# A change to a kernel

A Trainium2 kernel in Tile. Each change is traced through the code before it is run; then its result is given, and at the end why.

## The inputs

From the reference program:

~~~python
D_MODEL = 1024
BATCH = 1
SEQ = 256
DEPTH = 1
MLA_HEADS = 8
MLA_Q_RANK = 384
MLA_KV_RANK = 256
MLA_NOPE = 64
MLA_ROPE = 32
MLA_V = 64
ROPE_BASE = 10000.0
DIFF_HEADS = 4
DIFF_D = 64
IN_SPLITS = (MLA_Q_RANK, MLA_KV_RANK, MLA_ROPE,
             2 * DIFF_HEADS * DIFF_D, 2 * DIFF_HEADS * DIFF_D, DIFF_HEADS * 2 * DIFF_D)
IN_WIDTH = sum(IN_SPLITS)
IN_OFFSETS = tuple(int(v) for v in np.cumsum(IN_SPLITS)[:-1])
REL_BUCKETS = 32
REL_MAX_DIST = 128
MEM_LEN = 256
MEM_HEADS = 4
MEM_HEAD_DIM = D_MODEL // MEM_HEADS
D_FF = 2816
Q_BLOCK = 128
ALPHA = (2.0 * DEPTH) ** 0.25
BETA = (8.0 * DEPTH) ** -0.25
LN_EPS = 1e-5
RMS_EPS = 1e-6
DEPTH_2 = 2
HEAD_DIM = 64
N_HEADS = D_MODEL // HEAD_DIM
HEADS_A = (N_HEADS * 3) // 8
HEADS_B = N_HEADS // 4
HEADS_C = N_HEADS - HEADS_A - HEADS_B
D_A = HEADS_A * HEAD_DIM
D_B = HEADS_B * HEAD_DIM
D_C = HEADS_C * HEAD_DIM
D_MIX = D_A + D_B + D_C
D_PROJ = 2 * D_A + 2 * D_B + 3 * D_C
CONV_A_WIDTH = 31
CONV_C_WIDTH = 3
def setup_inputs(seed=0):
    out = dict(first_inputs(seed))
    for name, value in second_inputs(seed + 1).items():
        if name != "x":
            out[name + "_2"] = value
    for name, value in third_inputs(seed + 2).items():
        if name != "x":
            out[name + "_3"] = value
    return out
def setup_inputs(seed=0):
    import zlib
    import numpy as np
    out = dict(_drawn_inputs(seed))
    spreads = {}
    factors = {'q_norm_g': 8.0,
     'kv_norm_g': 8.0,
     'lam_q1': 3.017,
     'lam_k1': 4.56,
     'lam_q2': 2.973,
     'lam_k2': 4.108,
     'diff_norm_g': 3.338,
     'b_gate': 4.084,
     'norm1_g_3': 8.0,
     'q_norm_g_3': 8.0,
     'k_norm_g_3': 8.0,
     'conv_b_3': 8.0,
     'd_skip_3': 200.0,
     'ssd_norm_g_3': 8.0,
     'norm2_g_3': 8.0,
     'w_peer_q_3': 3.755,
     'peer_keys1_3': 3.769,
     'peer_keys2_3': 3.819,
     'peer_u_3': 4.098,
     'peer_v_3': 3.735}
    for name, (base, spread) in spreads.items():
        noise = np.random.default_rng([zlib.crc32(name.encode()), seed]).standard_normal(out[name].shape)
        drawn = base * np.exp(spread * noise) if base else spread * noise
        out[name] = __import__('jax').numpy.asarray(drawn.astype(out[name].dtype))
    for name, factor in factors.items():
        out[name] = (out[name] * factor).astype(out[name].dtype)
    return out
~~~

## The kernel

This version passes the check below. Parts that the changes do not touch are left out, as marked.

~~~python
import math
from contextlib import ExitStack
import numpy as np
import concourse.bass as bass
from concourse import mybir
F32 = mybir.dt.float32
F32R = mybir.dt.float32r
BF16 = mybir.dt.bfloat16
U32 = mybir.dt.uint32
AF = mybir.ActivationFunctionType
OP = mybir.AluOpType
AX = mybir.AxisListType
PSUM = bass.MemoryType.PSUM
# ... lines 14 to 24 stand in the diff
    def take(self, k=1):
        yield lambda: self.n >= k
        self.n -= k
    def put(self, k=1):
        self.n += k
class XT:
    def __init__(self, hi, lo, ready=False):
        self.p = hi, lo
        self.ev = [Event(), Event()]
        self.out = [Event(), Event()]
        if ready:
            for e in self.ev:
                e.t = 0.0
    def __getitem__(self, i):
        return self.p[i]
    def at(self, k, s=slice(None)):
        return self.p[0][:, k, s], self.p[1][:, k, s]
class LayerNorm:
    def __init__(self, K, xs, i, a, eps, T=True):
        self.K, self.xs, self.i, self.a, self.eps, self.T = K, xs, i, a, eps, T
        self.ys, self.xT = [], None
    def load(self):
        K = self.K
# ... lines 48 to 50 left out
        K, nc = self.K, self.K.nc
# ... lines 52 to 70 left out
class Gated:
    def __init__(self, K, ya):
        self.K, self.ya, self.xT = K, ya, None
    def load(self):
        pass
    def fin(self, t, acc):
        for n in range(2):
            y = self.ya[t][:, n * 512:n * 512 + 512]
            self.K.nc.vector.tensor_tensor(y, y, acc[n], op=OP.mult)
class LayerNormRms(LayerNorm):
    def __init__(self, K, xs, i, a, eps, row):
        super().__init__(K, xs, i, a, eps, False)
        self.row = row
# ... lines 84 to 91 left out
class RmsNorm:
    def __init__(self, K, xs, row, half=False, final=None, last=False, spill=None):
        self.K, self.xs, self.row, self.half, self.final, self.last, self.spill = K, xs, row, half, final, last, spill
    def load(self):
        K = self.K
# ... lines 97 to 99 left out
    def fin(self, t, acc):
        K, x = self.K, self.xs[t]
# ... lines 102 to 116 left out
        if self.spill is not None:
            K.nc.sync.dma_start(self.spill[ts(t)], x)
        K.rms_to_T(x, t, self.g, self.xT, lat)
class Kern:
# ... lines 121 to 128 stand in the diff
        if isinstance(w, (int, float)):
            return [self.now + w]
# ... lines 131 to 142 left out
    def spawn(self, gen, wait=None):
        self.tasks.append([self.cond(wait), gen])
# ... lines 145 to 160 left out
    def mm(self, out, a, b, start, stop):
        n = 1
        for s in b.shape[1:]:
            n *= s
        if b.dtype == F32:
            n = 4 * max(n, 256)
        elif b.dtype == F32R and n < 256:
            n *= 4
        self.now += max(n, 64) / 2.4
        self.nc.tensor.matmul(out, a, b, start=start, stop=stop)
    def tp(self, out, a, ident=None):
        self.now += 107
        self.nc.tensor.transpose(out, a, self.ident if ident is None else ident)
    def done(self, ev, lat):
        ev.t = self.now + lat
    def pool(self, ctx, name, bufs, **kw):
        return ctx.enter_context(self.tc.tile_pool(name=name, bufs=bufs, **kw))
    def open_base(self, ctx):
        self.const = self.pool(ctx, "const", 1)
        self.sm = self.pool(ctx, "sm", 2)
# ... lines 181 to 186 left out
        nc.gpsimd.affine_select(out=self.ident, in_=self.ident, compare_op=OP.not_equal, fill=1.0, base=0,
                                pattern=[[-1, 128]], channel_multiplier=1)
        self.c3 = 238
        self.nhalf = self.const.tile([128, 32], F32, name="nhalf")
        nc.vector.memset(self.nhalf, -0.5)
    def open_weights(self, ctx, raw=3, hi=4, lo=4):
        self.wr = self.pool(ctx, "wr", raw)
        self.wh = self.pool(ctx, "wh", hi)
        self.wl = self.pool(ctx, "wl", lo)
        self.base = self.wh, self.wl
        self.rings = [self.base]
    def more_weights(self, ctx, n, share=False):
        w = self.pool(ctx, "w2h", n), self.pool(ctx, "w2l", n)
        if share:
            self.rings = [self.base, w]
            ctx.callback(setattr, self, "rings", [self.base])
        return w
    def bank(self, shape):
        return self.ps.tile(shape, F32, name="w", tag="w")
    def t(self, shape, tag, pool=None, dt=F32, **kw):
# ... lines 207 to 212 stand in the diff
            self.rings = self.rings[1:] + [pool]
        wh, wl = pool
        eng = eng or self.one
        raw = self.wr.tile([128, 2048], F32, name="wraw", tag="wraw")
# ... lines 217 to 221 left out
            h = wh.tile([128, 1024], F32R, name="whi", tag="whi")
# ... lines 223 to 227 left out
        def get(k, c0=0, c1=cb):
            h, l = parts[k // kk]
# ... lines 230 to 235 stand in the diff
        self.mm(out, a[0], b[0], False, stop)
    def hl(self, src, hi, lo, eng=None):
        self.nc.scalar.activation(hi, src, AF.Copy)
        (eng or self.nc.vector).tensor_tensor(lo, src, hi.bitcast(F32), op=OP.subtract)
    def fm256(self, xT, w, kt=8, ncol=2):
# ... lines 241 to 246 left out
    def tm_w(self, name, nb, kt=8, kg=4, cb=512, lead=(), pool=None):
        return [self.W(self.A[name][lead + (g, nb)], kg, cb, pool) for g in range(kt // kg)]
    def tm_t(self, xT, ws, t, kt=8, cb=512):
        p = self.bank([128, 512])
        kg = kt // len(ws)
        for k in range(kt):
            self.mm3(p[:, :cb], xT.at(k, ts(t)), ws[k // kg](k % kg), k == 0, k == kt - 1)
        return p
# ... lines 255 to 257 left out
        src = self.A["rows"]
        self.nc.sync.dma_start(g, bass.AP(tensor=src.tensor, offset=src.offset + i * 1024, ap=[[0, 128], [1, n]]))
# ... lines 260 to 274 left out
    def new_xT(self, last=False):
# ... lines 276 to 279 left out
    def to_T(self, h, n, t, xT, k0=0):
# ... lines 281 to 305 left out
    def rms_to_T(self, x, t, g, xT, lat):
        rs = self.rms_rs(x)
        h = self.t([128, 1024], "hn", self.big)
        for j in range(2):
# ... lines 310 to 321 stand in the diff
        def weights(f, pool=None, eng=None):
            return [self.W(A[n][lead + (0, f)], 8, 256, pool, eng) for n in (n1, n3)]
# ... lines 324 to 331 left out
        def turn(h, t, hT):
            self.to_T(h, 2, t, hT)
# ... lines 334 to 340 stand in the diff
            for f in range(TM):
                if f == len(ws):
# ... lines 343 to 350 left out
        def up(f):
# ... lines 352 to 361 left out
            for e in h.ev:
# ... lines 363 to 381 stand in the diff
                    nxt.fin(t, acc[t])
# ... lines 383 to 393 left out
        sm = self.t([128, 16], "smx")
# ... lines 395 to 401 left out
    def scores4(self, t, nk, pool, mm, evac, halves=False):
# ... lines 403 to 419 left out
        for i, src in enumerate((P0[:, :128], P1[:, :128], P1[:, 128:256])):
# ... lines 421 to 427 left out
    def block1(self):
        nc, A = self.nc, self.A
        xT = self.new_xT()
        self.load_T(A["xT"], xT)
        xs = [self.t([128, 1024], f"x{t}", self.xp) for t in range(2)]
        def late():
            for t in range(2):
                nc.sync.dma_start(xs[t], A["x"][ts(t)])
            nc.sync.dma_start(self.cols, A["cols"])
# ... lines 437 to 454 stand in the diff
        self.nc.sync.dma_start(raw, src)
        r = raw.rearrange("p (k c) -> p k c", k=8)
        for j in range(2):
            s = (slice(None), slice(4 * j, 4 * j + 4))
# ... lines 459 to 477 stand in the diff
            gd = self.bcast(9, 128, "gd", m1)
# ... lines 479 to 485 stand in the diff
                sq = self.t([128, 1024], "sq", self.big, BF16, bufs=1)
                ms = self.t([128, 2], "ms2")
                nc.scalar.activation(sq[:, :384], ca[t][:, :384], AF.Square, scale=1.0, accum_out=ms[:, 0:1])
                nc.scalar.activation(sq[:, 384:640], ca[t][:, 384:640], AF.Square, accum_out=ms[:, 1:2])
                r1 = self.rstd(ms[:, 0:1], 1, 1.0 / 384, 1e-6)
                r2 = self.rstd(ms[:, 1:2], 1, 1.0 / 256, 1e-6, "rt")
                cn = ca[t]
                nc.vector.scalar_tensor_tensor(cn[:, :384], ca[t][:, :384], r1[:, :1], gq[:, :384],
                                               op0=OP.mult, op1=OP.mult)
                nc.vector.scalar_tensor_tensor(cn[:, 384:640], ca[t][:, 384:640], r2[:, :1], gq[:, 384:],
                                               op0=OP.mult, op1=OP.mult)
# ... lines 497 to 511 stand in the diff
                w = self.W(A["w_in_qk"][0, c], 8, 256)
                p = yield from self.fm256(xT, w)
                dst = (qd if c < 2 else kd)[:, 2 * (c % 2):2 * (c % 2) + 2]
                nc.scalar.activation(dst, p, AF.Copy)
            vd = [m1.tile([128, 512], F32, name=f"vd{t}") for t in range(2)]
            ws = self.tm_w("w_in_v", 0)
# ... lines 518 to 521 left out
            qT = m1.tile([96, 8, 256], F32, name="qT")
# ... lines 523 to 563 left out
            for j in range(2):
                w = self.W(A["w_kv_b"][0, j], 2, 512)
                for t in range(2):
                    p = self.bank([128, 4, 128])
                    pf = p.rearrange("p h d -> p (h d)")
# ... lines 569 to 573 left out
                    if j == 1:
                        self.spawn(turn(kt[t], kT, t), 1500)
# ... lines 576 to 581 stand in the diff
            def latent_attn(g):
                P = []
                for t in range(2):
                    nk = 128 * (t + 1)
                    mk = mask[:, 256 - nk:256]
                    def score(p, h):
                        self.mm(p, qT[:, 4 * g + h, ts(t)], kT[:, 4 * g + h, :nk], True, True)
# ... lines 589 to 608 left out
                def score(p, h):
                    b = slice(64 * (h % 2), 64 * (h % 2) + 64)
                    j = 2 * g + h // 2
                    self.mm(p, qd[b, j, ts(t)], kd[b, j, :nk], True, True)
# ... lines 613 to 673 left out
            for cb in range(2):
# ... lines 675 to 677 left out
                for i, w, src in ((1, wd, odT), (0, wm, oT)):
                    yield src.ev
                    for f in range(4):
                        for k in range(4):
                            self.mm3(ps[f][:, i], w(k, f * 128, f * 128 + 128), src.at(k), k == 0, k == 3)
                        if i == 0:
# ... lines 684 to 687 left out
                            nc.vector.tensor_tensor(a[:, 0], a[:, 0], a[:, 1], op=OP.add)
                            self.hl(a[:, 0], mixT[0][:, j], mixT[1][:, j])
# ... lines 690 to 696 stand in the diff
        q = []
# ... lines 698 to 705 left out
        Ssem.put(2)
        pv(2)
        yield
        pv(3)
# ... lines 710 to 720 stand in the diff
                    for kp, w in zip(grp, ws):
                        for b in range(2):
                            k = 2 * kp + b
                            self.mm3(acc[t][n], xT.at(k, ts(t)), w(b, n * 512, n * 512 + 512), k == 0, k == 7)
                        yield
                if grp[-1] == 3:
                    if t and nxt.xT:
# ... lines 728 to 752 stand in the diff
        large = 16 + (np.log(nf / np.float32(16)) / np.float32(math.log(8.0)) * np.float32(16)).astype(np.int32)
        bucket = np.where(n < 16, n, np.minimum(large, 31))
        for b in range(32):
            d = np.nonzero(bucket == b)[0]
# ... lines 757 to 771 stand in the diff
        qT = mp.tile([128, 8, 256], F32, name="mqT")
        kT = mp.tile([128, 8, 256], F32, name="mkT")
        for name, src, dst in (("mem_w_k", mT, kT), ("mem_w_q", xT, qT)):
# ... lines 775 to 780 left out
        oT = self.new_xT()
        P, ready = [None, None], [Event(), Event()]
        def attn(t):
            def score(p, h):
                for j in range(2):
                    self.mm(p, qT[:, 2 * h + j, ts(t)], kT[:, 2 * h + j], j == 0, j == 1)
# ... lines 787 to 822 left out
                out(h - 1)
# ... lines 824 to 838 stand in the diff
        nc, A = self.nc, self.A
        c0 = 16 + l * 111
        col = lambda i, j=None: self.cols[:, c0 + i:c0 + (i + 1 if j is None else j)]
        with ExitStack() as ctx:
            m = self.pool(ctx, "mx", 1)
            m2 = self.pool(ctx, "mx2", 2)
            wx = self.more_weights(ctx, 6, True)
            mixT = self.new_xT()
            eb, ec, ea = ([Event(), Event()] for _ in range(3))
            ws = m.tile([128, 4, 128], F32, name="ws")
# ... lines 849 to 854 left out
            def spatial(t, pb):
# ... lines 856 to 867 left out
                for h in range(4):
                    c = slice(h * 64, h * 64 + 64)
                    nc.vector.scalar_tensor_tensor(o[:, c], p[:, h], bs[:, h:h + 1], u[:, c], op0=OP.add, op1=OP.mult)
                yield 2500
# ... lines 872 to 881 stand in the diff
            left = Sem(0)
            ge = (nc.gpsimd,)
            def taps(j):
                for k in range(31):
                    wk = col(31 * j + k)
                    src = av[:, j, k:k + 256]
# ... lines 888 to 894 left out
            def norm_a(t):
# ... lines 896 to 907 left out
                for j in range(3):
                    nc.scalar.activation(y[:, j], p[:, j], AF.Silu, scale=col(96 + j), bias=col(99 + j))
# ... lines 910 to 916 stand in the diff
                hv = self.t([128, 256], "hv", m2)
                nc.scalar.activation(th, p[:, 1], AF.Tanh, scale=0.5)
                nc.scalar.activation(hv, p[:, 0], AF.Copy, scale=0.5)
                nc.vector.scalar_tensor_tensor(av[:, j, 30:], th, 1.0, hv, op0=OP.add, op1=OP.mult)
# ... lines 921 to 926 stand in the diff
                w = self.W(A["w_in_cx_2"][l, 0, j], 8, 256, eng=ge)
# ... lines 928 to 945 left out
            nxt.load()
# ... lines 947 to 952 stand in the diff
                            yield (ea if k < 3 else eb if k < 5 else ec)[t]
                            self.mm3(acc[t][n], mixT.at(k, ts(t)), w(0, n * 512, n * 512 + 512), k == 3, k == 2)
# ... lines 955 to 959 left out
    def block3(self, xs, xT):
        nc, A = self.nc, self.A
        xd = self.tc.dram_tile([256, 1024], F32, name="xres")
        with ExitStack() as ctx:
            p3 = self.pool(ctx, "p3", 1)
            ya = [p3.tile([128, 1024], F32, name=f"ya{t}") for t in range(2)]
# ... lines 966 to 974 stand in the diff
                    c = slice(n * 512, n * 512 + 512)
                    nc.vector.tensor_tensor(mixed[t][:, c], mixed[t][:, c], acc[t][n], op=OP.mult)
# ... lines 977 to 981 left out
    def gates3(self, name, xT, dst):
        nc = self.nc
        for n in range(2):
            c = slice(n * 512, n * 512 + 512)
            ws = self.tm_w(name, n)
# ... lines 987 to 991 left out
    def moba(self, xT, ctx, p3, ya):
        nc, A = self.nc, self.A
        a1 = self.pool(ctx, "ma", 1)
        a2 = self.pool(ctx, "mb", 2)
        self.more_weights(ctx, 4, True)
        S3, X3, pv1, left = Sem(3), Sem(3), Sem(1), Sem(0)
        dist = a1.tile([128, 256], F32, name="dist")
        nc.gpsimd.iota(dist, pattern=[[-1, 256]], base=128, channel_multiplier=1,
                       allow_small_or_imprecise_dtypes=True)
        nc.gpsimd.affine_select(out=dist, in_=dist, compare_op=OP.is_ge, fill=-NEG, base=128,
                                pattern=[[-1, 256]], channel_multiplier=1)
        oT = self.new_xT()
# ... lines 1004 to 1019 left out
        def attn(hf, g, qT, kT, v):
# ... lines 1021 to 1023 left out
                def score(p, h):
                    b = slice(64 * (h % 2), 64 * (h % 2) + 64)
                    j = 2 * g + h // 2
                    self.mm(p, qT[b, j, ts(t)], kT[b, j, :nk], True, True)
# ... lines 1028 to 1039 left out
            yield from self.causal_out(P, lambda h: (v[0][:, 4 * g + h], v[1][:, 4 * g + h]), oT, 4 * hf + 2 * g, S3, pv1)
            left.put()
        for hf in range(2):
            dst = [self.t([128, 4, 256], n + "T", a2) for n in "qk"]
            evs = [Event() for _ in range(4)]
            ws = [self.tm_w("w_in_q_3", hf), self.tm_w("w_in_k_3", hf)]
            for t in range(2):
                yield xT.ev[t]
                for i in range(2):
                    yield from X3.take()
                    p = self.tm_t(xT, ws[i], t)
# ... lines 1051 to 1068 left out
        nc, A = self.nc, self.A
# ... lines 1070 to 1072 left out
        sc = p3.tile([32, 3], F32, name="dtsc")
# ... lines 1074 to 1114 left out
        nc, A = self.nc, self.A
# ... lines 1116 to 1121 left out
        c3 = self.c3
# ... lines 1123 to 1131 left out
        acc = [[None, None], [None, None]]
        room, mroom, oroom, left = Sem(3), Sem(1), Sem(1), Sem(0)
# ... lines 1134 to 1245 left out
    def peer(self, xT, xd, out):
        nc, A = self.nc, self.A
        with ExitStack() as ctx:
            self.open_weights(ctx, 2, 3, 3)
            pk = self.pool(ctx, "pk", 1)
            i2T = pk.tile([128, 256], F32, name="i2T")
            i1T = pk.tile([128, 256], BF16, name="i1T")
            gws = pk.tile([128, 256, 3], BF16, name="gws")
            io = pk.tile([128, 128], BF16, name="io")
# ... lines 1255 to 1262 stand in the diff
                        for k in range(k0, k0 + 4):
                            self.mm3(ps[b], w(k, b * 128, b * 128 + 128), xT.at(k), k == 0, k == 7)
                    yield
                for b in range(2):
# ... lines 1267 to 1281 stand in the diff
                t0 = 4 * q
                B = self.t([128, 4, 128], "B", oh, BF16, bufs=3)
# ... lines 1284 to 1346 left out
            for t in range(2):
                for n in range(2):
# ... lines 1349 to 1374 stand in the diff
        nc.vector.max_index(idx[:, 0:8], val[:, 0:8], src)
# ... lines 1376 to 1439 stand in the diff
        with ExitStack() as ctx:
# ... lines 1441 to 1459 left out
def pack(W, kg, cb):
    K, N = W.shape
    return np.ascontiguousarray(W.reshape(K // (128 * kg), kg, 128, N // cb, cb).transpose(0, 3, 2, 1, 4)
                                ).reshape(K // (128 * kg), N // cb, 128, kg * cb)
def layout(i):
    i = {k: np.asarray(v) for k, v in i.items()}
    f = np.float32
    A = {}
# ... lines 1468 to 1471 left out
    for n in ("ffn1", "ffn2"):
        A[n + "_w1"] = pack(i[n + "_w1"][0], 8, 256)
# ... lines 1474 to 1480 stand in the diff
    A["w_kv_b"] = pack(i["w_kv_b"][0], 2, 512)
    A["w_gate"] = pack(i["w_gate"][0], 8, 256)
# ... lines 1483 to 1496 left out
    rows = np.zeros((32, 1024), f)
    put = [i["ln1_g"][0], i["ln1_b"][0], i["ln2_g"][0], i["ln2_b"][0], i["ln3_g"][0], i["ln3_b"][0],
           i["ln4_g"][0], i["ln4_b"][0], np.concatenate([i["q_norm_g"][0], i["kv_norm_g"][0]]), i["diff_norm_g"][0]]
# ... lines 1500 to 1545 left out
        A[n] = pack(i[n][0], 2, 1024)
    A["w_peer_q_3"] = pack(i["w_peer_q_3"][0], 8, 256)
    keys = np.stack([i["peer_keys1_3"][0], i["peer_keys2_3"][0]], 1)
# ... lines 1549 to 1560 left out
    A = {k: nc.dram_tensor("in_" + k, v.shape, mybir.dt.from_np(v.dtype), kind="ExternalInput").ap()
         for k, v in arrays.items()}
# ... lines 1563 to 1567 left out
~~~

## The check

Each version is built for the chip and then run in the instruction-level simulator with its race detector on. The run must end, and the outputs must be finite and agree with the reference within bounds. A version can fail by a data race, a semaphore race, a deadlock, NaN or inf, wrong values, a read of memory that it has not written, or a refusal by the build. The simulator fills memory that was never written with NaN and refuses most reads of bytes that still belong to an earlier tile. Tile gives a tile its slot at its first write; tiles of one tag take their slots in the order in which the code first writes them, while other ready work may be reordered; a deadlock over slots is found when the kernel is built. The race detector takes semaphore waits and drains, with what follows from them, as order. Queue order serves between TensorE's matmuls and transposes, except in the row-tile case below; on another engine it does not order a compute instruction's write after an earlier compute instruction's read, whatever the distance. It also counts as data races, when nothing orders them, two engines on one PSUM bank and 32-partition quadrant, reads included; two matmuls from different row tiles of one tiling mode into one bank and quadrant; and two Pool instructions in which different Q7 cores both read or both write the same 16 partitions, the cores being counted from each operand's start partition. A wait on an engine's compute instruction covers its earlier compute instructions. Most reads of SBUF or PSUM bytes last written under another tensor's name are refused, padding included.

## Change 1, to the kernel above

~~~diff
--- before.py
+++ after.py
@@ -14,11 +14,19 @@
 ALPHA = 2.0 ** 0.25
 NEG = -1.0e30
 L_LN, L_RMS, L_HL, L_GLU, L_SM, L_CP = 6000, 5000, 1500, 2200, 8000, 1200
-TAP, TOP = 500, 2300
+TAP, TOP = 500, 2400
 def ts(t):
     return slice(t * 128, t * 128 + 128)
 class Event:
     t = None
+class Pace:
+    def __init__(self, K, k):
+        self.K, self.k, self.at = K, k, 0.0
+    def __call__(self, us):
+        self.at = max(self.at, self.K.now - 3000) + us * self.k
+        e = Event()
+        e.t = self.at
+        return e
 class Sem:
     def __init__(self, n):
         self.n = n
@@ -121,8 +129,10 @@
     def __init__(self, tc, A):
         self.tc, self.nc, self.A = tc, tc.nc, A
         self.now, self.tasks = 0.0, []
+        self.made, self.coming = {}, []
         self.one = (self.nc.vector,)
         self.two = (self.nc.vector, self.nc.gpsimd)
+        self.mix = self.one
     def cond(self, w):
         if w is None:
             return []
@@ -207,6 +217,9 @@
         return (pool or self.sm).tile(shape, dt, name=tag, tag=tag, **kw)
     def W(self, src, kg, cb, pool=None, eng=None):
         nc = self.nc
+        key = src.tensor.name, src.offset
+        if key in self.made:
+            return self.made.pop(key)
         n = kg * cb
         if pool is None:
             pool = self.rings[0]
@@ -230,6 +243,10 @@
             o = (k % kk) * cb
             return h[:, o + c0:o + c1], l[:, o + c0:o + c1]
         return get
+    def ahead(self):
+        for src, kg, cb in self.coming:
+            self.made[src.tensor.name, src.offset] = self.W(src, kg, cb, self.base)
+        self.coming = []
     def mm3(self, out, a, b, start, stop):
         self.mm(out, a[1], b[0], start, False)
         self.mm(out, a[0], b[1], False, False)
@@ -310,12 +327,12 @@
             c = slice(j * 512, j * 512 + 512)
             self.nc.vector.scalar_tensor_tensor(h[:, c], x[:, c], rs, g[:, c], op0=OP.mult, op1=OP.mult)
         self.spawn(self.tchain(h, t, xT), lat)
-    def ffn(self, xT, n1, n3, n2, nxt, lead=(), swap=False):
+    def ffn(self, xT, n1, n3, n2, nxt, lead=()):
         with ExitStack() as ctx:
             self.hp = self.pool(ctx, "hp", 4)
             self.w2 = self.more_weights(ctx, 8)
-            yield from self.ffn_(xT, n1, n3, n2, nxt, lead, swap)
-    def ffn_(self, xT, n1, n3, n2, nxt, lead, swap):
+            yield from self.ffn_(xT, n1, n3, n2, nxt, lead)
+    def ffn_(self, xT, n1, n3, n2, nxt, lead):
         nc, A = self.nc, self.A
         NF, TM, TAIL = 11, 2, 3
         acc = [[None, None], [None, None]]
@@ -334,7 +351,7 @@
             self.done(hT.ev[t], L_HL)
             yield
         hs = [new_h() for _ in range(TM)]
-        pools = (self.w2 if swap else None), self.w2
+        pools = self.base, self.w2
         ws = [weights(0, pools[0])]
         for t in range(2):
             yield xT.ev[t]
@@ -363,19 +380,22 @@
                 self.done(e, L_GLU + L_HL)
             return h
         def down(fs):
-            ws = [self.W(A[n2][lead + (f, 0)], 2, 1024, self.w2) for f in fs]
+            ws = {f: self.W(A[n2][lead + (f, 0)], 2, 1024, self.w2) for f in fs}
             last = fs[-1] == NF - 1
+            if last:
+                self.ahead()
             for t in range(2):
                 for n in range(2):
                     if acc[t][n] is None:
                         acc[t][n] = self.bank([128, 512])
             for t in range(2):
-                for n in range(2):
-                    for w, f in zip(ws, fs):
-                        yield hs[f].ev[t]
-                        for b in range(2):
-                            self.mm3(acc[t][n], hs[f].at(b, ts(t)), w(b, n * 512, n * 512 + 512),
-                                     f == 0 and b == 0, f == NF - 1 and b == 1)
+                for part in (fs[:-1], fs[-1:]) if last and t == 0 else (fs,):
+                    for n in range(2):
+                        for f in part:
+                            yield hs[f].ev[t]
+                            for b in range(2):
+                                self.mm3(acc[t][n], hs[f].at(b, ts(t)), ws[f](b, n * 512, n * 512 + 512),
+                                         f == 0 and b == 0, f == NF - 1 and b == 1)
                 if last:
                     if t:
                         yield nxt.xT.out[0]
@@ -437,18 +457,27 @@
             yield
         self.spawn(late(), 20000)
         n = LayerNorm(self, xs, 0, 2.0 * ALPHA, 4e-5)
+        prep = {}
+        self.spawn(self.prepare(prep), 60000)
+        wa = A["w_in_a"]
+        self.coming = [(wa[0, 0][:, k * 336:k * 336 + m * 336], m, 336) for k, m in ((0, 3), (3, 3), (6, 2))]
         yield from self.ffn(xT, "ffn1_w1", "ffn1_w3", "ffn1_w2", n)
         n, n0 = LayerNorm(self, n.ys, 1, ALPHA, 1e-5), n
-        yield from self.mixer1(n0.xT, n)
+        mixT = yield from self.mixer1(n0.xT, prep)
+        self.coming = [(A["mem_w_k"][0, c], 8, 256) for c in range(2)]
+        yield from self.out_proj(mixT, "w_o", n)
         with ExitStack() as ctx:
             mp = self.pool(ctx, "memp", 1)
             self.sp = self.pool(ctx, "sp", 2)
             self.more_weights(ctx, 4, True)
             n, n0 = LayerNorm(self, n.ys, 2, ALPHA, 1e-5), n
-            yield from self.mem_attn(n0.xT, n, mp)
+            oT = yield from self.mem_attn(n0.xT, mp)
+        self.coming = [(A[k][0, 0], 8, 256) for k in ("ffn2_w1", "ffn2_w3")]
+        yield from self.out_proj(oT, "mem_w_o", n)
         n0 = n
         n = LayerNormRms(self, n0.ys, 3, 2.0 * ALPHA, 4e-5, 10)
-        yield from self.ffn(n0.xT, "ffn2_w1", "ffn2_w3", "ffn2_w2", n, swap=True)
+        self.coming = [(A[k][0, 0, 0], 8, 256) for k in ("ffn1_w_gate_2", "ffn1_w_up_2")]
+        yield from self.ffn(n0.xT, "ffn2_w1", "ffn2_w3", "ffn2_w2", n)
         return n.ys, n.xT
     def load_T(self, src, xT):
         raw = self.wr.tile([128, 2048], F32, name="wraw", tag="wraw")
@@ -459,19 +488,14 @@
             self.hl(r[s], xT[0][s], xT[1][s])
         for e in xT.ev:
             e.t = self.now
-    def mixer1(self, xT, nxt):
+    def mixer1(self, xT, prep):
         nc, A = self.nc, self.A
         mm = nc.tensor.matmul
         with ExitStack() as ctx:
             m1 = self.pool(ctx, "m1", 1)
-            self.sp = self.pool(ctx, "sp", 3)
             pA = ExitStack()
             a1 = self.pool(pA, "a1", 1)
-            mask = m1.tile([128, 256], F32, name="mask")
-            nc.gpsimd.memset(mask, 0.0)
-            nc.gpsimd.affine_select(out=mask, in_=mask, compare_op=OP.is_ge, fill=NEG, base=128,
-                                    pattern=[[-1, 256]], channel_multiplier=1)
-            bias = self.rel_bias(m1, a1)
+            wx = self.more_weights(pA, 3, True)
             rot = a1.tile([128, 2, 2, 32], F32, name="rot")
             nc.sync.dma_start(rot, A["rope"])
             gq = self.bcast(8, 640, "gq", a1)
@@ -479,7 +503,6 @@
             nc.vector.tensor_scalar(gd, gd, 0.8, None, op0=OP.mult)
             bg = m1.tile([128, 16], F32, name="bg")
             nc.vector.tensor_scalar(bg, self.cols[:, 0:16], 0.5, None, op0=OP.mult)
-            nlam = self.lam(m1, a1)
             ca = [a1.tile([128, 672], F32, name=f"ca{t}") for t in range(2)]
             cT = XT(a1.tile([128, 5, 256], F32R, name="cTh"), a1.tile([128, 5, 256], F32R, name="cTl"))
             def latent(t):
@@ -497,15 +520,19 @@
                 yield 5000
                 self.to_T(cn, 5, t, cT)
                 self.done(cT.ev[t], L_HL)
-            for j in range(2):
-                ws = self.tm_w("w_in_a", j, cb=336)
-                for t in range(2):
-                    yield xT.ev[t]
-                    p = self.tm_t(xT, ws, t, cb=336)
-                    nc.scalar.activation(ca[t][:, j * 336:(j + 1) * 336], p[:, :336], AF.Copy)
-                    if j == 1:
-                        self.spawn(latent(t))
+            ws = []
+            for t in range(2):
+                yield xT.ev[t]
+                for j in range(2):
+                    if t == 0:
+                        ws.append([self.W(A["w_in_a"][0, j][:, k * 336:(k + m) * 336], m, 336, self.base if 3 * j + k < 4 else wx)
+                                   for k, m in ((0, 3), (3, 3), (6, 2))])
+                    p = self.bank([128, 512])[:, :336]
+                    for k in range(8):
+                        self.mm3(p, xT.at(k, ts(t)), ws[j][k // 3](k % 3), k == 0, k == 7)
+                    nc.scalar.activation(ca[t][:, j * 336:(j + 1) * 336], p, AF.Copy)
                     yield
+                self.spawn(latent(t))
             qd = m1.tile([128, 4, 256], F32, name="qd")
             kd = m1.tile([128, 4, 256], F32, name="kd")
             for c in range(4):
@@ -576,6 +603,16 @@
             yield lambda: left.n == 4
             pA.close()
             b1 = self.pool(ctx, "b1", 1)
+            self.sp = self.pool(ctx, "sp", 3)
+            mask = b1.tile([128, 256], F32, name="mask")
+            nc.gpsimd.memset(mask, 0.0)
+            nc.gpsimd.affine_select(out=mask, in_=mask, compare_op=OP.is_ge, fill=NEG, base=128,
+                                    pattern=[[-1, 256]], channel_multiplier=1)
+            bias = b1.tile([128, 8, 256], F32, name="bias")
+            rows = prep["rows"]
+            nc.sync.dma_start(bias, bass.AP(tensor=rows.tensor, offset=rows.offset + 127,
+                                            ap=[[510, 128], [128 * 511, 8], [1, 256]]))
+            nlam = prep["nlam"]
             S3, pv1 = Sem(3), Sem(1)
             oT = XT(b1.tile([128, 4, 256], F32R, name="oTh"), b1.tile([128, 4, 256], F32R, name="oTl"))
             sc = 96 ** -0.5
@@ -690,7 +727,7 @@
                         yield
             for e in mixT.ev:
                 self.done(e, 2500)
-            yield from self.out_proj(mixT, "w_o", nxt)
+        return mixT
     def causal_out(self, P, v, oT, j, Ssem, lock):
         yield from lock.take()
         o = self.bank([128, 2, 256])
@@ -710,11 +747,17 @@
         lock.put()
         s = (slice(None), slice(j, j + 2))
         self.hl(o, oT[0][s], oT[1][s])
-    def out_proj(self, xT, name, nxt, lead=()):
+    def out_proj(self, xT, name, nxt, n=6):
+        with ExitStack() as ctx:
+            w2 = self.more_weights(ctx, n)
+            yield from self.out_proj_(xT, name, nxt, [self.base] + [w2 if n > 2 * i else self.base for i in range(3)])
+    def out_proj_(self, xT, name, nxt, pools):
         nxt.load()
         acc = [[self.bank([128, 512]) for _ in range(2)] for _ in range(2)]
         for grp in ([0], [1], [2, 3]):
-            ws = [self.W(self.A[name][lead + (kp, 0)], 2, 1024) for kp in grp]
+            ws = [self.W(self.A[name][kp, 0], 2, 1024, pools[kp]) for kp in grp]
+            if grp[-1] == 3:
+                self.ahead()
             for t in range(2):
                 yield xT.ev[t]
                 for n in range(2):
@@ -728,25 +771,24 @@
                         yield nxt.xT.out[0]
                     nxt.fin(t, acc[t])
                     yield
-    def lam(self, pool, tmp):
+    def prepare(self, prep):
         nc = self.nc
         src = self.A["lam"]
-        lp = self.t([128, 6, 64], "tmp", tmp)
+        lp = self.t([128, 1024], "hn", self.big)[:, :384].rearrange("p (i d) -> p i d", i=6)
         l, pr = lp[:, :4], lp[:, 4:]
         nc.sync.dma_start(l, bass.AP(tensor=src.tensor, offset=src.offset, ap=[[0, 128], [64, 4], [1, 64]]))
-        s = pool.tile([128, 4], F32, name="lams")
+        s = self.t([128, 4], "lams", self.const)
         nc.vector.tensor_tensor(pr, l[:, 0:4:2], l[:, 1:4:2], op=OP.mult)
         nc.vector.tensor_reduce(s[:, :2], pr, axis=AX.X, op=OP.add)
         nc.scalar.activation(s[:, 2:4], s[:, 0:2], AF.Exp)
-        r = pool.tile([128, 1], F32, name="nlam")
+        r = self.t([128, 1], "nlam", self.const)
         nc.vector.tensor_tensor(r, s[:, 3:4], s[:, 2:3], op=OP.subtract)
         nc.vector.tensor_scalar(r, r, -(0.8 - 0.6 * math.exp(0.0)), None, op0=OP.add)
-        return r
-    def rel_bias(self, pool, tmp):
-        nc = self.nc
-        rb = tmp.tile([8, 32], F32, name="rb")
+        prep["nlam"] = r
+        yield 5000
+        hn = self.t([128, 1024], "hn", self.big)
+        rb, row = hn[:8, 512:544], hn[:8, :512]
         nc.sync.dma_start(rb, self.A["rel_biasT"])
-        row = self.t([8, 512], "tmp", tmp)
         nc.gpsimd.memset(row, NEG)
         n = np.arange(256)
         nf = np.maximum(n, 1).astype(np.float32)
@@ -757,15 +799,14 @@
             if len(d):
                 d0, d1 = int(d[0]), int(d[-1])
                 nc.vector.tensor_copy(row[:, 255 - d1:256 - d0], rb[:, b:b + 1].to_broadcast([8, d1 - d0 + 1]))
+            if b % 8 == 7:
+                yield 5000
         scr = self.tc.dram_tile([8, 512], F32, name="rbscr")
-        rep = self.tc.dram_tile([8, 128, 511], F32, name="rbrep")
+        rows = self.tc.dram_tile([8, 128, 511], F32, name="rbrep")
         nc.sync.dma_start(scr, row)
-        nc.sync.dma_start(rep, bass.AP(tensor=scr.tensor, offset=scr.offset, ap=[[512, 8], [0, 128], [1, 511]]))
-        o = pool.tile([128, 8, 256], F32, name="bias")
-        nc.sync.dma_start(o, bass.AP(tensor=rep.tensor, offset=rep.offset + 127,
-                                     ap=[[510, 128], [128 * 511, 8], [1, 256]]))
-        return o
-    def mem_attn(self, xT, nxt, mp):
+        nc.sync.dma_start(rows, bass.AP(tensor=scr.tensor, offset=scr.offset, ap=[[512, 8], [0, 128], [1, 511]]))
+        prep["rows"] = rows
+    def mem_attn(self, xT, mp):
         nc, A = self.nc, self.A
         mT = XT(mp.tile([128, 8, 256], F32R, name="mTh"), mp.tile([128, 8, 256], F32R, name="mTl"))
         self.load_T(A["memT"], mT)
@@ -824,15 +865,21 @@
         out(3)
         for e in oT.ev:
             self.done(e, L_HL)
-        yield from self.out_proj(oT, "mem_w_o", nxt)
+        return oT
     def block2(self, xs, xT):
         for l in range(2):
             n = RmsNorm(self, xs, 11 + 4 * l, True)
+            self.coming = [(self.A["w_in_b_2"][l, g, 0], 4, 512) for g in range(2)]
             yield from self.ffn(xT, "ffn1_w_gate_2", "ffn1_w_up_2", "ffn1_w_down_2", n, (l,))
             n, n0 = RmsNorm(self, xs, 12 + 4 * l), n
+            self.coming = [(self.A[k][l, 0, 0], 8, 256) for k in ("ffn2_w_gate_2", "ffn2_w_up_2")]
             yield from self.mixer2(n0.xT, l, n)
             n, n0 = RmsNorm(self, xs, 14, True) if l == 0 else RmsNorm(self, xs, 21, True, 18), n
-            yield from self.ffn(n0.xT, "ffn2_w_gate_2", "ffn2_w_up_2", "ffn2_w_down_2", n, (l,), True)
+            if l == 0:
+                self.coming = [(self.A[k][1, 0, 0], 8, 256) for k in ("ffn1_w_gate_2", "ffn1_w_up_2")]
+            else:
+                self.coming = [(self.A["w_in_q_3"][g, 0], 4, 512) for g in range(2)]
+            yield from self.ffn(n0.xT, "ffn2_w_gate_2", "ffn2_w_up_2", "ffn2_w_down_2", n, (l,))
             xT = n.xT
         return xs, xT
     def mixer2(self, xT, l, nxt):
@@ -872,10 +919,9 @@
                 self.to_T(o, 2, t, mixT, 3)
                 self.done(eb[t], L_HL)
             wb = self.tm_w("w_in_b_2", 0, lead=(l,))
-            for t in range(2):
-                yield xT.ev[t]
-                self.spawn(spatial(t, self.tm_t(xT, wb, t)))
-                yield
+            yield xT.ev[0]
+            self.spawn(spatial(0, self.tm_t(xT, wb, 0)))
+            yield
             av = m.tile([128, 3, 30 + 256], F32, name="av")
             nc.gpsimd.memset(av[:, :, :30], 0.0)
             cv = m.tile([128, 3, 256], F32, name="cv")
@@ -910,7 +956,7 @@
                 self.hl(y, mixT[0][:, 0:3, ts(t)], mixT[1][:, 0:3, ts(t)])
                 self.done(ea[t], 3000)
             for j in range(3):
-                w = self.W(A["w_in_a_2"][l, 0, j], 8, 256)
+                w = self.W(A["w_in_a_2"][l, 0, j], 8, 256, wx)
                 yield xT.ev
                 p = yield from self.fm256(xT, w)
                 th = self.t([128, 256], "th", m2)
@@ -921,6 +967,8 @@
                 self.spawn(taps(j))
             for t in range(2):
                 self.spawn(norm_a(t), lambda: left.n == 3)
+            self.spawn(spatial(1, self.tm_t(xT, wb, 1)))
+            yield
             cc = m.tile([128, 3, 2 + 256], F32, name="cc")
             nc.gpsimd.memset(cc[:, :, :2], 0.0)
             for j in range(3):
@@ -947,6 +995,8 @@
             acc = [[self.bank([128, 512]) for _ in range(2)] for _ in range(2)]
             for grp, pool in (((3, 4), self.base), ((5, 6), self.base), ((7, 0, 1, 2), wx)):
                 ws = [self.W(A["w_out_2"][l, k, 0], 1, 1024, pool, ge) for k in grp]
+                if pool is wx:
+                    self.ahead()
                 for t in range(2):
                     for n in range(2):
                         for k, w in zip(grp, ws):
@@ -966,9 +1016,10 @@
             with ExitStack() as c2:
                 self.sp = self.pool(c2, "sp", 3)
                 oT, dt = yield from self.moba(xT, c2, p3, ya)
-                yield from self.out_proj(oT, "w_attn_o_3", Gated(self, ya))
+            yield from self.out_proj(oT, "w_attn_o_3", Gated(self, ya), 2)
             mixed = [self.t([128, 1024], "hn", self.big) for _ in range(2)]
-            acc = yield from self.ssd(xT, ctx, dt, mixed)
+            with ExitStack() as c2:
+                acc = yield from self.ssd(xT, c2, dt, mixed)
             mixT = self.new_xT()
             for t in range(2):
                 for n in range(2):
@@ -1255,8 +1306,8 @@
             nc.gpsimd.iota(io, pattern=[[1, 128]], base=0, channel_multiplier=0, allow_small_or_imprecise_dtypes=True)
             oh = self.pool(ctx, "oh", 2)
             actA = pk.tile([128, 64, 256], F32, name="actA")
-            def u_pair(c, dst):
-                w = self.W(A["peer_uT"][0, c], 8, 256)
+            def u_pair(c, dst, eng=None):
+                w = self.W(A["peer_uT"][0, c], 8, 256, eng=eng)
                 ps = [self.bank([128, 256]) for _ in range(2)]
                 for k0 in (0, 4):
                     for b in range(2):
@@ -1267,15 +1318,11 @@
                     nc.scalar.activation(dst[:, (2 * c + b) % 64], ps[b], AF.Gelu)
             with ExitStack() as c2:
                 tk = self.pool(c2, "tk", 1)
+                self.more_weights(c2, 3, True)
                 left = Sem(0)
-                with ExitStack() as c3:
-                    s = yield from self.scores_peer(xT, tk, self.pool(c3, "tq", 1))
-                tk = self.pool(c2, "tk2", 1)
-                self.more_weights(c2, 3, True)
-                for t in range(2):
-                    self.spawn(self.topk(t, s, tk, i1T, i2T, gws, left))
+                yield from self.scores_peer(xT, tk, i1T, i2T, gws, left)
                 for c in range(32):
-                    yield from u_pair(c, actA)
+                    yield from u_pair(c, actA, self.mix)
                 yield lambda: left.n == 2
             actB = self.pool(ctx, "actB", 1).tile([128, 64, 256], F32, name="actB")
             def onehot(q, half):
@@ -1349,26 +1396,28 @@
                     c = slice(n * 512, n * 512 + 512)
                     nc.vector.tensor_tensor(x[:, t, c], x[:, t, c], acc[t][n], op=OP.add)
                     nc.sync.dma_start(out[ts(t), c], x[:, t, c])
-    def scores_peer(self, xT, tk, tq):
+    def scores_peer(self, xT, tk, i1T, i2T, gws, left):
         nc, A = self.nc, self.A
-        keys = tq.tile([128, 16, 128], F32, name="keys")
-        nc.sync.dma_start(keys, A["keysT"])
-        qT = tq.tile([128, 16, 256], F32, name="pq")
-        for c in range(8):
-            w = self.W(A["w_peer_q_3"][0, c], 8, 256)
+        s, room = [], Sem(5)
+        self.spawn(self.topk(s, room, tk, i1T, i2T, gws, left))
+        def score(h, q, keys):
+            p = self.bank([128, 2, 2, 128])
+            for t in range(2):
+                for i in range(2):
+                    self.mm(p[:, t, i], q[:, i, ts(t)], keys[:, i], True, True)
+            s.append(self.t([128, 2, 2, 128], "psc", tk, bufs=5))
+            nc.scalar.activation(s[h], p, AF.Copy)
+            yield
+        for h in range(8):
+            w = self.W(A["w_peer_q_3"][0, h], 8, 256)
             yield xT.ev
             p = yield from self.fm256(xT, w)
-            nc.scalar.activation(qT[:, 2 * c:2 * c + 2], p, AF.Copy)
-        s = []
-        for t in range(2):
-            s.append(tk.tile([128, 16, 128], F32, name=f"sc{t}"))
-            for j in range(0, 16, 4):
-                p = self.bank([128, 4, 128])
-                for i in range(4):
-                    self.mm(p[:, i], qT[:, j + i, ts(t)], keys[:, j + i], True, True)
-                nc.scalar.activation(s[t][:, j:j + 4], p, AF.Copy)
-                yield
-        return s
+            q = self.t([128, 2, 256], "pq", tk, bufs=3)
+            nc.scalar.activation(q, p, AF.Copy)
+            keys = self.t([128, 2, 128], "keys", tk, bufs=3)
+            nc.sync.dma_start(keys, A["keysT"][:, 2 * h:2 * h + 2])
+            yield from room.take()
+            self.spawn(score(h, q, keys), 2500)
     def top16(self, src, val, idx, tmp):
         nc = self.nc
         nc.vector.max(val[:, 0:8], src)
@@ -1376,64 +1425,70 @@
         nc.vector.match_replace(out=tmp, in_to_replace=val[:, 0:8], in_values=src, imm_value=-3.0e38)
         nc.vector.max(val[:, 8:16], tmp)
         nc.vector.max_index(idx[:, 8:16], val[:, 8:16], tmp)
-    def topk(self, t, s, tk, i1T, i2T, gws, left):
+    def topk(self, s, room, tk, i1T, i2T, gws, left):
         nc = self.nc
-        io16 = tk.tile([128, 16], F32, name=f"io16{t}")
+        pace = Pace(self, TOP)
+        io16 = tk.tile([128, 16], F32, name="io16")
         nc.gpsimd.iota(io16, pattern=[[1, 16]], base=0, channel_multiplier=0, allow_small_or_imprecise_dtypes=True)
-        if t:
-            yield lambda: left.n == 1
-        v = self.t([128, 16, 16], "kv", tk)
-        ix = self.t([128, 16, 16], "kix", tk, U32)
-        tmp = self.t([128, 256], "ktmp", tk)
-        for j in range(16):
-            self.top16(s[t][:, j], v[:, j], ix[:, j], tmp[:, :128])
-            if j % 2:
-                yield TOP
-        ixf = self.t([128, 16, 16], "kixf", tk)
-        nc.vector.tensor_copy(ixf, ix)
-        cand = self.t([128, 8, 16, 16], "cand", tk)
-        nc.vector.tensor_tensor(cand, v[:, 0:16:2, :, None].to_broadcast([128, 8, 16, 16]),
-                                v[:, 1:16:2, None, :].to_broadcast([128, 8, 16, 16]), op=OP.add)
-        sv = self.t([128, 8, 16], "sv", tk)
-        pos = self.t([128, 8, 16], "pos", tk, U32)
+        two = lambda shape, tag, dt=F32: [self.t(shape, f"{tag}{t}", tk, dt) for t in range(2)]
+        v, sv = two([128, 16, 16], "kv"), two([128, 8, 16], "sv")
+        ix, pos = two([128, 16, 16], "kix", U32), two([128, 8, 16], "pos", U32)
         for h in range(8):
-            self.top16(cand[:, h].rearrange("p a b -> p (a b)"), sv[:, h], pos[:, h], tmp)
-            yield TOP
-        g = self.t([128, 3, 8, 16], "kg", tk)
-        sv0 = sv
-        sv = self.t([128, 8, 16], "se", tk)
-        nc.vector.tensor_tensor(sv, sv0, sv0[:, :, 0:1].to_broadcast([128, 8, 16]), op=OP.subtract)
-        nc.scalar.activation(sv, sv, AF.Exp)
-        sm = self.t([128, 8], "ksm", tk)
-        nc.vector.tensor_reduce(sm, sv, axis=AX.X, op=OP.add)
-        nc.vector.reciprocal(sm, sm)
-        nc.vector.tensor_tensor(g[:, 2], sv, sm[:, :, None].to_broadcast([128, 8, 16]), op=OP.mult)
-        for half, sh in ((0, OP.logical_shift_right), (1, OP.bitwise_and)):
-            pi = self.t([128, 8, 16], "pi", tk, U32)
-            nc.vector.tensor_scalar(pi, pos, 4 if half == 0 else 15, None, op0=sh)
-            pf = self.t([128, 8, 16], "pf", tk)
-            nc.vector.tensor_copy(pf, pi)
-            for h in range(8):
-                o = self.t([128, 16, 16], "koh", tk)
-                nc.vector.tensor_tensor(o, pf[:, h, :, None].to_broadcast([128, 16, 16]),
-                                        io16[:, None, :].to_broadcast([128, 16, 16]), op=OP.is_equal)
-                nc.vector.tensor_tensor(o, o, ixf[:, 2 * h + half, None, :].to_broadcast([128, 16, 16]), op=OP.mult)
-                nc.vector.tensor_reduce(g[:, half, h], o, axis=AX.X, op=OP.add)
-                if h % 2:
-                    yield TOP
-        yield 4000
-        p = self.bank([128, 3, 128])
-        for j in range(3):
-            self.tp(p[:, j], g[:, j].rearrange("p h k -> p (h k)"))
-        nc.vector.tensor_copy(i1T[:, ts(t)], p[:, 0])
-        nc.vector.tensor_copy(i2T[:, ts(t)], p[:, 1])
-        r = self.t([128, 128], "kr", tk)
-        nc.vector.tensor_copy(r, p[:, 2])
-        for j in range(3):
-            nc.vector.tensor_copy(gws[:, ts(t), j], r)
-            if j < 2:
-                nc.vector.tensor_tensor(r, r, gws[:, ts(t), j], op=OP.subtract)
-        left.put()
+            yield lambda: len(s) > h
+            yield 600
+            for t in range(2):
+                for i in range(2):
+                    tmp = self.t([128, 256], "ktmp", tk, bufs=2)
+                    self.top16(s[h][:, t, i], v[t][:, 2 * h + i], ix[t][:, 2 * h + i], tmp[:, :128])
+                    yield pace(1.0)
+                cand = self.t([128, 16, 16], "cand", tk, bufs=2)
+                nc.vector.tensor_tensor(cand, v[t][:, 2 * h, :, None].to_broadcast([128, 16, 16]),
+                                        v[t][:, 2 * h + 1, None, :].to_broadcast([128, 16, 16]), op=OP.add)
+                tmp = self.t([128, 256], "ktmp", tk, bufs=2)
+                self.top16(cand.rearrange("p a b -> p (a b)"), sv[t][:, h], pos[t][:, h], tmp)
+                yield pace(2.0)
+            room.put()
+        es = two([128, 8, 16], "se")
+        for e, x in zip(es, sv):
+            nc.vector.tensor_tensor(e, x, x[:, :, 0:1].to_broadcast([128, 8, 16]), op=OP.subtract)
+        for e in es:
+            nc.scalar.activation(e, e, AF.Exp)
+        for t in range(2):
+            ixf = self.t([128, 16, 16], "kixf", tk)
+            nc.vector.tensor_copy(ixf, ix[t])
+            g = self.t([128, 3, 8, 16], "kg", tk)
+            e = es[t]
+            sm = self.t([128, 8], "ksm", tk)
+            nc.vector.tensor_reduce(sm, e, axis=AX.X, op=OP.add)
+            nc.vector.reciprocal(sm, sm)
+            nc.vector.tensor_tensor(g[:, 2], e, sm[:, :, None].to_broadcast([128, 8, 16]), op=OP.mult)
+            yield pace(1.0)
+            for half, sh in ((0, OP.logical_shift_right), (1, OP.bitwise_and)):
+                pi = self.t([128, 8, 16], "pi", tk, U32)
+                nc.vector.tensor_scalar(pi, pos[t], 4 if half == 0 else 15, None, op0=sh)
+                pf = self.t([128, 8, 16], "pf", tk)
+                nc.vector.tensor_copy(pf, pi)
+                for h in range(8):
+                    o = self.t([128, 16, 16], "koh", tk, bufs=3)
+                    nc.vector.tensor_tensor(o, pf[:, h, :, None].to_broadcast([128, 16, 16]),
+                                            io16[:, None, :].to_broadcast([128, 16, 16]), op=OP.is_equal)
+                    nc.gpsimd.tensor_tensor(o, o, ixf[:, 2 * h + half, None, :].to_broadcast([128, 16, 16]), op=OP.mult)
+                    nc.vector.tensor_reduce(g[:, half, h], o, axis=AX.X, op=OP.add)
+                    if h % 2:
+                        yield pace(1.6)
+            yield 3000
+            p = self.bank([128, 3, 128])
+            for j in range(3):
+                self.tp(p[:, j], g[:, j].rearrange("p h k -> p (h k)"))
+            nc.vector.tensor_copy(i1T[:, ts(t)], p[:, 0])
+            nc.vector.tensor_copy(i2T[:, ts(t)], p[:, 1])
+            r = self.t([128, 128], "kr", tk)
+            nc.vector.tensor_copy(r, p[:, 2])
+            for j in range(3):
+                nc.vector.tensor_copy(gws[:, ts(t), j], r)
+                if j < 2:
+                    nc.vector.tensor_tensor(r, r, gws[:, ts(t), j], op=OP.subtract)
+            left.put()
 def build(tc, A, out, upto=4):
     K = Kern(tc, A)
     def main():
@@ -1474,7 +1529,7 @@
         A[n + "_w3"] = pack(i[n + "_w3"][0], 8, 256)
         A[n + "_w2"] = pack(i[n + "_w2"][0], 2, 1024)
     w = i["w_in"][0]
-    A["w_in_a"] = pack(w[:, :672], 4, 336)
+    A["w_in_a"] = pack(w[:, :672], 8, 336)
     A["w_in_qk"] = pack(w[:, 672:1696], 8, 256)
     A["w_in_v"] = pack(w[:, 1696:], 4, 512)
     A["w_q_b"] = pack(i["w_q_b"][0], 3, 384)
~~~

### Trace

Step 1. The hunks in order.
- Constants: `TOP` becomes 2400; new `Pace` returns an Event with a time.
- `Kern`: `made`, `coming`, `mix`. `W` pops a ready weight by `(src.tensor.name, src.offset)` before it picks a ring. `ahead` loads the `coming` list into `self.base`.
- `ffn`: `swap` is gone, pools are `self.base, self.w2`; `down` keeps a dict, calls `ahead` at the last group and splits t=0.
- `block1`: spawns `prepare`, sets `coming`, moves `out_proj` out of the mixers' contexts.
- `mixer1`: `w_in_a` in six pieces, a 3-slot `wx` pair; mask, bias and `sp` move after `pA.close()`.
- `out_proj`: own w2 pair of n slots, calls `ahead`.
- `prepare`: lambda and bias rows in "hn" tiles and `const`.
- `block2`/`mixer2`: `coming` lists; `spatial(1)` moves after the `w_in_a_2` loop.
- `block3`: `out_proj` outside `c2`, `ssd` in its own context.
- `peer`: the score projection and top-k are fused per head; tags psc, pq, keys, ktmp, cand, koh.
- `layout`: `w_in_a` is packed (8, 336).

Step 2. Do the `w_in_a` pieces index correctly? The pack gives [1, 2, 128, 2688]. Pieces start at 0, 1008, 2016 with 3, 3, 2 k-tiles; k=7 takes `ws[j][7 // 3]` = piece 2, index 1, column 336 of 672. In `coming` the slice is `k * 336:k * 336 + m * 336` of `wa[0, 0]`, with the same offsets 0, 1008, 2016, so the keys agree. A piece has at most 1008 columns, one `[128, 1024]` tile. Base then holds three ready pieces, plus j=1, k=0 (3 < 4): four. The other two of j=1 go to `wx`, two of three slots. It fits `hi=4, lo=4`.

Step 3. `prepare`: who writes each byte? `l` is written by DMA and `pr` by the vector product before the reduce. `rb` is hn[:8, 512:544], filled by DMA; `row` is memset at hn[:8, :512], then copied into. The two do not overlap. The DRAM rows are written before `prep["rows"]` is set. Start is at 60000 and the yields add about 25000. One f of ffn1 costs 2*2*8*3*256/2.4 = about 10000 going up, so eleven exceed 110000. Hence both `prep` entries exist before `mixer1` uses them. The bias pattern `[[510, 128], [128 * 511, 8], [1, 256]]` at 127 ends at 127 + 510*127 + 255 = 65152 within a head of 65408.

Step 4. Do results outlive their pools? `mem_attn` and `moba` return `oT = self.new_xT()`, outside `mp` and `c2`. The allocation of `mixT` in `mixer1` is on a line left out, as is that of `dt`; nothing is claimed of them.

Step 5. `out_proj` pools. With n=6, kp 1, 2, 3 take two slots each of w2: six. With n=2, kp 1 takes w2, while kp 0, 2, 3 take base: six tiles over four slots, but the kp 0 tiles are last read in group [0], before group [2, 3] is needed. Then `ahead` runs. For `mem_w_k` it loads two weights of 2048 columns, four tiles, which wait only for kp 0 and earlier tiles. These release.

Step 6. The ready weights hold base slots until consumed. Does anything that must run earlier ask for base?
- ffn: `ws = [weights(0, pools[0])]` pops both at once, and its next weights go to `self.w2`. Nothing asks for base first.
- `mem_w_k`: c=0 and c=1 are consumed in turn, with later columns behind them.
- `mixer2`: `wb` fills all four base slots until `spatial(1, self.tm_t(xT, wb, 1))`. Between, `w_in_a_2` is loaded with the explicit `wx`, two tiles at a time out of six, so the bridge avoids base.
- `moba`: taken next.

Step 7. `moba`. The last ffn of `block2` sets `self.coming = [(self.A["w_in_q_3"][g, 0], 4, 512) for g in range(2)]`. `ahead` loads g=0 and g=1 into `self.base`. Each has 4*512 = 2048 columns, two "whi" and two "wlo" tiles, so four of four slots of each. The opening call's arguments are on a line left out; the defaults are 4 and 4, and the `3 * j + k < 4` rule of step 2 matches them.

Then `self.more_weights(ctx, 4, True)` sets rings to [base, w]. In the hf=0 trip, `ws = [self.tm_w("w_in_q_3", hf), self.tm_w("w_in_k_3", hf)]`. The two q weights return through `return self.made.pop(key)`, above `pool = self.rings[0]`, so the ring does not turn. Then k g=0 takes rings[0] = base, and k g=1 takes w. Before the change the order was q0 base, q1 w, k0 base, k1 w: four and four. Now base is asked for six tiles and w for two.

Step 8. Can k g=0 get its slots in time? The loop is t outer, i inner: q(t0), k(t0), q(t1), k(t1). Every q tile is read at both t, so none is released before q(t1). k(t0) opens with `ws[0](0)`, whose hi tile is k g=0 part 0 and waits for a base slot, hence for q(t1).

Could q(t1) be scheduled first, as other ready work? Its output is `p = self.bank([128, 512])`, tag "w" of `ps`, requested after the bank of k(t0). Tiles of one tag are first written in code order, so q(t1) may not write its bank until k(t0) has written its own with its first matmul. That matmul needs k g=0. The cycle closes: k g=0 slot, q(t1) reads, q(t1) bank, k(t0) first matmul, k g=0 slot.

Step 9. Can the lines left out before the hf loop undo it? They print no calls. A ring `W` there, used before q, would itself draw from the full base and meet the same wait. Only an explicit-pool call would leave things as traced. No printed line turns the ring without using base.

Step 10. The remaining places, briefly. `peer` top-k: `room` is Sem(5) with psc bufs=5, and `s[h]` is appended before `len(s) > h` passes. The Pool multiply on `koh` touches SBUF only, all operands fp32. `pace(...)` gives an Event for the scheduler's condition. `left.put()` runs twice for `left.n == 2`. `keysT[:, 2 * h:2 * h + 2]` matches [128, 2, 128]. Each PSUM score tile is 2*2*128*4 = 2 KiB, one bank, and the Trainium skill's PSUM page allows it. The first_mm clearing between the four score groups is harmless: each is a single matmul, start and stop both True.

Step 11. Weighing. Space totals cannot be formed from the printed lines. The indexing and lifetimes printed hold. The one cycle found is in `moba` at hf=0: preloaded q weights fill base while the unturned ring sends k g=0 there too. It does not depend on timing, and would be found when slots are assigned at build. The forecast is a deadlock.

Verdict before the run: it deadlocks (chance of passing: 14 in 100).

### Result

The version deadlocked.

~~~text
DeadlockException: Deadlock detected!
Tile whi_16802 (needed by I-16804, InstActivation from kernel.py::238) is waiting for a slot of tag 'whi' (without tag= or offset=, a tile's tag is its name) of pool 'wh' (bufs=4); all of that tag's slots are held by whi_16615, whi_16619, whi_16625, whi_16629.
Tile wraw_17135 (needed by I-17136, InstDMACopy from kernel.py::230) is waiting for a slot of tag 'wraw' (without tag= or offset=, a tile's tag is its name) of pool 'wr' (bufs=3); all of that tag's slots are held by wraw_16800, wraw_17001, wraw_17065.
If the tiles on a line above must be live at the same time, raise bufs= for their tag or give some of them another tag.
  line 1619, in kernel: with _tile.TileContext(nc) as tc:
~~~

## Trying a fix

Steps 7 and 8 found it: whi_16802 is likely the first tile of `w_in_k_3`, the four holders whi_16615 to whi_16629 the preloaded q weights, and wraw_16800 its raw; wraw_17135 queues behind. The first k pair needs slots outside base; `moba`'s own pair has four.

~~~diff
--- before.py
+++ after.py
@@ -1045,5 +1045,5 @@
         a1 = self.pool(ctx, "ma", 1)
         a2 = self.pool(ctx, "mb", 2)
-        self.more_weights(ctx, 4, True)
+        kpool = self.more_weights(ctx, 4, True)
         S3, X3, pv1, left = Sem(3), Sem(3), Sem(1), Sem(0)
         dist = a1.tile([128, 256], F32, name="dist")
@@ -1094,5 +1094,5 @@
             dst = [self.t([128, 4, 256], n + "T", a2) for n in "qk"]
             evs = [Event() for _ in range(4)]
-            ws = [self.tm_w("w_in_q_3", hf), self.tm_w("w_in_k_3", hf)]
+            ws = [self.tm_w("w_in_q_3", hf), self.tm_w("w_in_k_3", hf, pool=None if hf else kpool)]
             for t in range(2):
                 yield xT.ev[t]
~~~

At hf=0 q keeps four base slots and k takes the four of `moba`'s pair, so k(t0) needs no release by q(t1). An explicit pool leaves the ring unturned, and hf=1 alternates two weights to each pool as before. No space is added. The risks are a ring weight asked for on a line left out before q, and second faults in `ssd` or `peer`, which this run may not have reached; a pass is somewhat likelier than not. Chance of passing: 66 in 100.

The patched version passed the check.

The patched version built, ran and agreed with the reference; it was not run on a chip. That bears out as the fault the first k weight drawn from base while the q tiles held all four of its slots, and is a cure: q keeps base, k takes `kpool` at hf=0, the preload stays, and nothing printed is given up. At hf=1 the ring order is as before the change. Which tiles the message numbers name was a guess at left-out lines, marked likely; the link through the banks is not printed in the message.

## Why change 1 failed

The rule is the check's: tiles of one tag are first written in code order, so where the first matmul into a bank tile needs a weight whose load waits for a slot, the first write of every later bank tile of that tag waits too. Here the t=1 q projection, which would release the q tiles, begins with such a write.

Before the change each of the four loads turned the ring, so base and the second pair got four tiles each, and none of the four waited on q tiles still to be read at t=1.

On a chip. The build stops while the instructions are being ordered, so no program exists and nothing reaches a chip.

On a chip. The build stops while the instructions are being ordered, so no program exists and nothing reaches a chip.

The trace in hindsight. The forecast of a deadlock was right, and steps 7 and 8 decided it. Step 9 rested on left-out lines before the hf loop, and step 8 on the bank order that the message does not print; the pass of the patched version, which changes only where the first k weights go, shows that their pool made the deadlock, but does not test the bank order by itself. Step 4 left `mixT` and `dt` open; the patched version has those lines too, so its run settles them for the simulator.

To carry over. When a weight is preloaded and its later call returns early, check whether that call also advanced a ring of pools, and recount the slots each following load takes while the preloaded tiles are still to be read.
